# Two-layer hybrid forward pass: SSD, gated linear attention, HGRN and SwiGLU

A Trainium2 kernel in raw Bass, and a series of changes to it. Each change is traced through the code, then its result is given.

The dense projections run as a numbered sequence of weight units: the sync engine loads a unit into one of four `raw` buffers, the scalar engine rounds it into `whi`, a subtraction leaves the remainder in `wlo`, and the tensor engine multiplies high and low parts into one of two bank pairs of `PD`. The semaphores `hi_ready`, `lo_ready`, `unit_done` and `pair_read` count units, and the waits on the last three allow for an offset of `CREDIT`. Between and inside these units the vector and scalar engines evacuate the products and run the convolution, the chunked state-space scan and the two gated recurrences, while the pool makes low parts, masks and constants. Each engine has its own instruction stream, so every hand-over of a buffer rests on a semaphore or a drain. FFN, mixer and output phases follow in the order of the plan, with the residual stream kept in `H`.

## The kernel

This version passes the check below. Parts that the changes do not touch are left out, as marked.

~~~python
from contextlib import ExitStack
import concourse.bass as bass
from concourse import mybir
F = mybir.dt.float32
FR = mybir.dt.float32r
I32 = mybir.dt.int32
ALU = mybir.AluOpType
ACT = mybir.ActivationFunctionType
ds = bass.ds
P = 128
D = 1024
KT = D // P
TP, TS = 512, 32
T = TP + TS
HT = T // 2
CH = 128
NC = TP // CH
TPAD = TP + CH
FF = 2816
FT = FF // P
GROUPS = [(0, 12), (12, 10)]
NXT = 12
HA, PA = 16, 64
COL_Z, COL_XBC, COL_DT, COL_Q, COL_K, COL_V, COL_G, COL_LR = 0, 1024, 2560, 2576, 3088, 3600, 4624, 5648
EPS = 1e-6
TINY = 1e-30
CREDIT = 4
TREE = [64, 32, 16, 8, 4, 2, 1]
LV = len(TREE) + 1
V_F1, V_MIX, V_F2, V_FIN, V_CW, V_CB, V_SN = 0, 16, 32, 48, 56, 104, 116
V_GN, V_HN, V_BG, V_LB = 128, 130, 131, 135
NV = 143
NORM_COL = [V_F1, V_MIX, V_F2, V_F1 + 8, V_MIX + 8, V_F2 + 8, V_FIN]
FIRST = 3
# ... lines 35 to 39 left out
    def ffn(tag):
        for g, (_, nf) in enumerate(GROUPS):
            phase(f"{tag}_up{g}", 2 * nf, KT)
            phase(f"{tag}_down{g}", KT, nf)
# ... lines 44 to 57 left out
def build(nc, a, o):
    phases, unit_rows = dense_plan()
    plan = {name: (u, n, k) for name, u, n, k in phases}
    with ExitStack() as ctx:
        def sem(name):
            return ctx.enter_context(nc.semaphore(name))
# ... lines 64 to 73 left out
        H = place("H", [KT, T], w)
        XH = place("XH", [KT, T], w, FR)
        XL = place("XL", [KT, T], w, FR)
# ... lines 77 to 80 left out
        RS = place("RS", [T], w)
        LR = place("LR", [T], w)
        HSS = at("HSS", [D], w[0])
        SQ = place("SQ", [T], w)
        ACC = place("ACC", [T], w)
# ... lines 86 to 90 left out
        LB = place("LB", [4, KT], w)
        eps = place("eps", [1], w)
        TRI = place("TRI", [P], w)
        MASK = place("MASK", [5, P], w)
# ... lines 95 to 99 left out
        YF = place("YF", [KT, TPAD], w)
        yout = place("yout", [2, D], w)
        w = [free]
        AH = place("AH", [12, T], w, FR)
        AL = place("AL", [12, T], w, FR)
        TG = place("TG", [T], w)
        TU = place("TU", [T], w)
        AV = place("AV", [T], w)
        w = [free]
        DTG = place("DTG", [T], w)
        WGK = place("WGK", [512], w)
        keep_ab = w[0]
        XC = place("XC", [NXT, T], w)
        YH = at("YH", [KT, T], keep_ab, FR)
        keep_sz = w[0]
        SZ = place("SZ", [KT, T], w)
        YL = at("YL", [KT, T], keep_sz, FR)
        ssd0 = w[0]
        XE = [place(f"XE{b}", [T + 6], w) for b in range(2)]
        CV = [place(f"CV{b}", [T + 3], w) for b in range(2)]
        DTW = place("DTW", [8, T], w)
        XLAST = place("XLAST", [P], w)
# ... lines 122 to 124 left out
        DC = LR
        XCC = place("XCC", [NXT, CH], w)
        DCC = place("DCC", [CH], w)
        DCT = place("DCT", [P], w)
        CE = place("CE", [HA], w)
        EE = place("EE", [HA], w)
        DE = place("DE", [HA], w)
        HIO = at("HIO", [KT, P], w[0])
        XD = place("XD", [D], w)
        HSIO = at("HSIO", [KT, P], w[0])
        XDE = place("XDE", [D], w)
        BT = place("BT", [2 * P], w)
        CBM = place("CBM", [2, CH], w)
        LM = place("LM", [4, 4, CH], w)
        EP = place("EP", [KT, CH], w)
        Y = place("Y", [KT, CH], w)
        RY = place("RY", [2, CH], w)
        assert w[0] >= conv_end
        CLST = place("CLST", [P], w)
        HS = place("HS", [D], w)
        DCOL = place("DCOL", [KT], w)
        D16 = place("D16", [1], w)
        SEL = [at(f"SEL{q}", [4, P], raw_at[q] + 8 * P * 4) for q in range(4)]
        SELP = place("SELP", [KT, P], w)
# ... lines 149 to 164 left out
        GM = scan_memory("g_", keep_ab, 2)
        w = [GM["end"]]
        ON = place("ON", [KT, T], w)
        w = [keep_ab]
        GOH = place("GOH", [KT, T], w, FR)
        GOL = place("GOL", [KT, T], w, FR)
        GG = place("GG", [T], w)
        GS = place("GS", [T], w)
        assert w[0] <= GM["end"]
        CM = scan_memory("c_", free, 1)
        w = [CM["end"]]
        COH = place("COH", [KT, T], w, FR)
        COL = place("COL", [KT, T], w, FR)
        PD = ctx.enter_context(nc.psum_tensor("PD", [P, 4, 512], F))
        PM = ctx.enter_context(nc.psum_tensor("PM", [P, 4, 512], F))
        def pair(b):
            return PD[:, 2 * (b % 2):2 * (b % 2) + 2, 0:HT]
        def two(x):
            return x.rearrange("p (s t) -> p s t", s=2)
        def tile(x, m):
            return x[:, ds(m, 1), :].rearrange("p a t -> p (a t)")
        names = """hi_ready lo_ready unit_done pair_read consts_made rows_landed vec_psum vec_ready x_psum h_ready
            xh_ready xl_ready sq_ready acc_done ms_ready rs_ready gate_scaled silu_done act_made ah_ready al_ready
            lowrank_landed lb_in lb_exp small_landed masks_made conv_ready xc_ready z_scaled sz_ready
            dt_abs dt_exp dt_plus dt_log last_rows last_psum last_copied last_stored d_psum selectors
            chunk_copied chunk_turned chunk_dct end_psum end_diff end_exp x_scaled cb_psum cb_masked
            cum_psum cum_diff decay_exp decay_made spread_psum spread_exp y_psum y_gated y_squared y_mean y_rstd
            y_weighted yh_ready yl_ready state_psum state_new h0_psum h0_landed h0_ready hout_psum hout_copied
            hout_stored scan_consts_made st_ready last_taken wg_copied gk_psum pre_act forget_made logs_made b_ready e1_ready
            kd_diff kd_exp kd_ready gk_read v_taken tree_diff tree_exp tree_made turned turned_read level_psum level_placed
            kv_psum s_ready o_psum o_copied o_mean o_rstd o_scaled oh_ready head_out s0_landed sp_stored ss_stored
            g_scaled gs_ready go_made goh_ready gol_ready y_ready yt_psum yt_copied yc_read""".split()
        S = {n: sem(n) for n in names}
# ... lines 198 to 202 left out
        def hold(e, s, value):
            engines[e].wait_ge(s, value)
            if not isinstance(value, int):
                engines[e].sem_inc(passed[e], 1)
        def states_out(e):
            e.wait_ge(S["last_stored"], 32)
            e.wait_ge(S["hout_stored"], 64)
        def loop(e, lo, hi, body):
            if hi - lo >= 2:
                with engines[e].Fori(lo, hi) as i:
                    body(i)
            elif hi - lo == 1:
                body(lo)
        block = ctx.enter_context(nc.Block())
        @block.sync
        def _(sp):
# ... lines 219 to 234 left out
                def body(i):
                    for b in range(4):
                        s = (u0 + b) % 4
                        load(u0 + 4 * i + b, s, view(b, i), k).then_inc(raw_landed[s], 16)
                loop("sp", start, n // 4 if end is None else end, body)
            def ffn(tag, gu, down):
                gu = gu.rearrange("(k p) n -> p k n", p=P)
                for g, (f0, nf) in enumerate(GROUPS):
                    columns(f"{tag}_up{g}", lambda b, i: gu[:, :, ds(i * (2 * P) + ((b % 2) * FF + (f0 + b // 2) * P), P)])
                    dn = down[f0 * P:(f0 + nf) * P, :].rearrange("(k p) n -> p k n", p=P)
                    columns(f"{tag}_down{g}", lambda b, i: dn[:, :, ds(i * (4 * P) + b * P, P)])
# ... lines 246 to 254 left out
            load(u, u % 4, win[:, :, COL_DT:COL_DT + HA], KT, HA, 0).then_inc(raw_landed[u % 4], 16)
            load(u, u % 4, win[:, :, COL_LR:COL_LR + 16], KT, 16, 32).then_inc(S["lowrank_landed"], 16)
            columns("ab_xbc", plain(win, COL_XBC), 0, 1)
            sp.wait_ge(S["h_ready"], 2 * KT)
            sp.dma_start(WGK[32:48, :], a["gla_w_gk"][0]).then_inc(S["small_landed"], 16)
            sp.dma_start(DTW[0:HA, 7, 0:1], a["ssm_dt_bias"].rearrange("o h -> h o")).then_inc(S["small_landed"], 16)
            sp.dma_start(DTW[0:HA, 7, 1:2], a["ssm_a_log"].rearrange("o h -> h o")).then_inc(S["small_landed"], 16)
            sp.dma_start(D16[32:48, 0:1], a["ssm_d"].rearrange("o h -> h o")).then_inc(S["small_landed"], 16)
            ssm = "o b (m e) p n -> (e p) (o b m) n"
            for e in range(2):
# ... lines 265 to 276 left out
            u0 = plan["ab_heads"][0]
            def gla(h):
                for b, col in enumerate([ds(h * P + COL_Q, P), ds(h * P + COL_K, P),
                                         ds(h * (2 * P) + COL_V, P), ds(h * (2 * P) + (COL_V + P), P)]):
# ... lines 281 to 299 left out
        def _(pool):
# ... lines 301 to 314 left out
            for n, hf in enumerate(TREE[2:]):
# ... lines 316 to 322 left out
                pool.affine_select(out=right, in_=right, compare_op=ALU.is_ge, fill=0.0, base=hf - 1,
                                   pattern=[[2 * hf, nodes], [0, hf]], channel_multiplier=-1)
            pool.drain().then_inc(S["masks_made"], 1)
            def clear_selectors():
                pool.memset(SELP[:, :, :], 0.0)
                pool.memset(HS[:, :], 0.0)
            def select_heads(q):
                pool.memset(SEL[q][:, :, :], 0.0)
                pool.drain()
                pool.affine_select(out=SEL[q][:, :, :], in_=SEL[q][:, :, :], compare_op=ALU.not_equal, fill=1.0,
                                   base=-32 - 4 * q, pattern=[[-1, 4], [0, P]], channel_multiplier=1)
            def select_pairs():
                pool.drain()
                halves = SELP[:, :, :].rearrange("p m (e q) -> p m e q", e=2)
                pool.affine_select(out=halves, in_=halves, compare_op=ALU.not_equal, fill=1.0,
                                   base=-32, pattern=[[-2, KT], [-1, 2], [0, PA]], channel_multiplier=1)
                pool.drain().then_inc(S["selectors"], 1)
            def scan_consts(m):
                pool.memset(m["rm"][:, :], 1.0)
                pool.memset(m["att"][:, :, :], 0.0)
                pool.memset(m["ats"][:, :], 0.0)
                pool.memset(m["vw"][:, :, T:TPAD], 0.0)
                pool.memset(m["kd"][:, T:TPAD], 0.0)
                pool.drain()
                pool.memset(m["rm"][:, 0:T:CH], 0.0)
                pool.drain().then_inc(S["scan_consts_made"], 1)
            def lo(u, i, k):
                hold("pool", S["hi_ready"], u + 4 * i + 1)
                pool.tensor_tensor(wlo[u % 2][:, 0:k, :], raw[u % 4][:, 0:k, :],
                                   whi[u % 2][:, 0:k, :].bitcast(F), ALU.subtract).then_inc(S["lo_ready"], 1)
            for name, u0, n, k in phases:
                first = 0
                if name == "ab_xbc":
                    for b in range(NXT):
                        lo(u0 + b, 0, k)
                        if b in (2, 3, 4, 5):
                            select_heads(b - 2)
                        if b == 6:
                            clear_selectors()
                        if b == 7:
                            select_pairs()
                    continue
                if name in ("ab_heads", "c_heads"):
                    lo(u0, 0, k)
                    lo(u0 + 1, 0, k)
                    if name == "ab_heads":
                        pool.wait_ge(S["unit_done"], u0 + CREDIT)
                        states_out(pool)
                        scan_consts(GM)
                    else:
                        pool.wait_ge(S["h_ready"], 5 * KT)
                        scan_consts(CM)
                    lo(u0 + 2, 0, k)
                    lo(u0 + 3, 0, k)
                    first = 1
                def body(i):
                    for b in range(min(4, n)):
                        lo(u0 + b, i, k)
                loop("pool", first, max(n // 4, 1), body)
        @block.scalar
        def _(act):
            A = act.activation
            def logs_set():
                act.preload_act_table_set("natural_log_exp_and_others")
            def hi(ps, i, k):
                hold("act", raw_landed[ps % 4], 16 * i + 16 * (ps // 4 + 1))
                if ps == plan["ab_small"][0]:
                    act.wait_ge(S["lowrank_landed"], 16)
                hold("act", S["unit_done"], 4 * i + (ps - 1 + CREDIT))
                A(whi[ps % 2][:, 0:k, :], raw[ps % 4][:, 0:k, :], ACT.Copy).then_inc(S["hi_ready"], 1)
            def run(name, evac):
                u0, n, k = plan[name]
                steps = max(n // 4, 1)
                def body(i):
                    for b in range(min(4, n)):
                        hi(u0 + b + 2, i, k)
                        evac(i, b)
                loop("act", 0, steps - 1, body)
                i = steps - 1
                for b in range(min(4, n)):
                    ahead = u0 + 4 * i + b + 2
                    if ahead < len(unit_rows):
                        hi(ahead, 0, unit_rows[ahead])
                    evac(i, b)
            def x_out(e, m, final=False):
                hold("act", S["h_ready"], m + (e * KT + 1))
                if not final:
                    A(tile(XH, m), tile(H, m), ACT.Copy, scale=vec[:, ds(m + NORM_COL[e], 1)]).then_inc(S["xh_ready"], 1)
                hold("act", S["acc_done"], m + (9 * e + 1))
                A(SQ[:, :], tile(H, m), ACT.Square).then_inc(S["sq_ready"], 1)
            def rms(e):
                logs_set()
                act.wait_ge(S["ms_ready"], e + 1)
                A(two(LR[:, :]), PM[:, 0:2, 0:HT], ACT.Ln, scale=1.0 / D, bias=eps[:, 0:1])
                act.drain()
                A(RS[:, :], LR[:, :], ACT.Exp, scale=-0.5).then_inc(S["rs_ready"], 1)
            hidden = [0]
            def ffn(tag, e, final=False):
                for g, (f0, nf) in enumerate(GROUPS):
                    base = hidden[0]
                    def up(i, b):
                        if b % 2 == 0:
                            hold("act", S["gate_scaled"], 2 * i + (base + b // 2 + 1))
                            A(TG[:, :], TG[:, :], ACT.Silu).then_inc(S["silu_done"], 1)
                        else:
                            hold("act", S["act_made"], 2 * i + (base + b // 2 + 1))
                            A(tile(AH, 2 * i + b // 2), AV[:, :], ACT.Copy).then_inc(S["ah_ready"], 1)
                    run(f"{tag}_up{g}", up)
                    hidden[0] += nf
                    run(f"{tag}_down{g}", (lambda i, b: x_out(e, 4 * i + b, final)) if g else (lambda i, b: None))
                rms(e)
            act.sem_inc(S["xc_ready"], 2)
            act.wait_ge(S["vec_psum"], 1)
            A(vec[:, 0:P], PM[:, 2, 0:P], ACT.Copy)
            A(vec[:, P:NV], PM[:, 2, P:NV], ACT.Copy)
            A(cst[:, :], PM[:, 2, 2 * P:2 * P + 36], ACT.Copy)
            act.drain().then_inc(S["vec_ready"], 1)
            act.wait_ge(S["lb_in"], 1)
            A(LB[:, 1, :], LB[:, 0, :], ACT.Exp).then_inc(S["lb_exp"], 1)
            for u in range(2):
                act.wait_ge(raw_landed[u], 16)
                A(whi[u][:, 0:KT, :], raw[u][:, 0:KT, :], ACT.Copy).then_inc(S["hi_ready"], 1)
            for m in range(KT):
                x_out(0, m)
            rms(0)
            ffn("l0f1", 1)
            run("ab_small", lambda i, b: None)
            def xbc(i, b):
                hold("act", S["conv_ready"], 4 * i + (b + 1))
                A(XC[:, ds(4 * i + b, 1), 0:TP].rearrange("p a t -> p (a t)"), CV[b % 2][:, 0:TP], ACT.Silu)
                A(XC[:, ds(4 * i + b, 1), TP:T].rearrange("p a t -> p (a t)"), CV[b % 2][:, TP + 3:T + 3], ACT.Silu)
                act.drain().then_inc(S["xc_ready"], 1)
            run("ab_xbc", xbc)
            def dt_exps():
                act.wait_ge(S["dt_abs"], 1)
                A(DTW[0:HA, 2, :], DTW[0:HA, 1, :], ACT.Exp, scale=-1.0)
                A(DTW[0:HA, 7, 2:3], DTW[0:HA, 7, 1:2], ACT.Exp)
                act.drain().then_inc(S["dt_exp"], 1)
            def dt_log():
# ... lines 462 to 472 left out
            def z(i, b):
                hold("act", S["z_scaled"], 4 * i + (b + 1))
                A(tile(SZ, 4 * i + b), tile(SZ, 4 * i + b), ACT.Silu).then_inc(S["sz_ready"], 1)
                {1: dt_exps, 2: small_copies, 3: dt_log}.get(4 * i + b, lambda: None)()
            run("ab_z", z)
# ... lines 478 to 497 left out
            def chunk_norm(c, t0, n=CH):
                hold("act", S["y_mean"], c + 1)
                ry = RY[:, :, :].rearrange("p g t -> p (g t)")
                A(ry, PM[:, 3, 2 * CH:4 * CH], ACT.Ln, scale=2.0 / D, bias=eps[:, 0:1])
                act.drain()
                A(ry, ry, ACT.Exp, scale=-0.5).then_inc(S["y_rstd"], 1)
                hold("act", S["y_weighted"], c + 1)
                A(YH[:, :, ds(t0, n)], Y[:, :, 0:n], ACT.Copy).then_inc(S["yh_ready"], 1)
            def state_rows(k, dst):
                act.wait_ge(S["hout_psum"], k + 1)
# ... lines 508 to 522 left out
            run("ab_outy", lambda i, b: state_rows(1, HSIO) if 4 * i + b == 0 else None)
            def heads(name, nh, m, g0, scale, t0):
                u0 = plan[name][0]
                nv = m["nv"]
# ... lines 527 to 604 left out
                def rstd(j):
                    act.wait_ge(S["o_mean"], j + g0 + 1)
                    A(two(m["rh"][:, :]), PM[:, 2:4, 0:HT], ACT.Ln, scale=1.0 / (nv * P), bias=eps[:, 0:1])
                    act.drain()
                    A(m["rh"][:, :], m["rh"][:, :], ACT.Exp, scale=-0.5).then_inc(S["o_rstd"], 1)
                def out_hi(j):
                    if not gla:
# ... lines 612 to 667 left out
            heads("ab_heads", 4, GM, 0, 1.0 / 16.0, 0)
            def gate(i, b):
                hold("act", S["g_scaled"], 4 * i + (b + 1))
                A(GS[:, :], GG[:, :], ACT.Silu).then_inc(S["gs_ready"], 1)
                hold("act", S["go_made"], 4 * i + (b + 1))
                A(tile(GOH, 4 * i + b), GG[:, :], ACT.Copy).then_inc(S["goh_ready"], 1)
# ... lines 674 to 684 left out
                if c >= 2:
                    act.wait_ge(y_stored[c % 2], 16 * (c // 2))
                A(yout[:, c % 2, :], PM[:, 2 * (c % 2):2 * (c % 2) + 2, :].rearrange("p s t -> p (s t)"), ACT.Copy).then_inc(S["yt_copied"], 1)
        @block.vector
        def _(dve):
            TT, STT, TSC = dve.tensor_tensor, dve.scalar_tensor_tensor, dve.tensor_scalar
            def run(name, evac):
                u0, n, _ = plan[name]
                def body(i):
                    for b in range(min(2, n)):
                        hold("dve", S["unit_done"], 2 * i + (u0 + b + 1 + CREDIT))
                        evac(2 * i + b, u0 + b, b)
                loop("dve", 0, max(n // 2, 1), body)
            def x_out(e, m, final=False):
                if not final:
                    hold("dve", S["xh_ready"], m + (e * KT + 1))
                    STT(tile(XL, m), tile(H, m), vec[:, ds(m + NORM_COL[e], 1)], tile(XH, m).bitcast(F),
                        ALU.mult, ALU.subtract).then_inc(S["xl_ready"], 1)
                hold("dve", S["sq_ready"], m + (e * KT + 1))
                TT(ACC[:, :], ACC[:, :], SQ[:, :], ALU.add)
                dve.drain().then_inc(S["acc_done"], 1)
            def clear_acc():
                dve.memset(ACC[:, :], 0.0)
                dve.drain().then_inc(S["acc_done"], 1)
            def residual(e, scale, with_x, final=False):
                def evac(m, ps, b):
                    STT(two(tile(H, m)), pair(ps), scale, two(tile(H, m)), ALU.mult, ALU.add)
                    dve.drain().then_inc(S["pair_read"], 1)
                    if with_x:
                        dve.sem_inc(S["h_ready"], 1)
                        x_out(e, m, final)
                return evac
            hidden = [0]
            def ffn(tag, e, final=False):
                dve.wait_ge(S["rs_ready"], e)
                for g, (f0, nf) in enumerate(GROUPS):
                    base = hidden[0]
                    def up(u, ps, b):
                        if b == 0:
                            TT(two(TG[:, :]), pair(ps), two(RS[:, :]), ALU.mult).then_inc(S["gate_scaled"], 1)
                            dve.drain().then_inc(S["pair_read"], 1)
                            return
# ... lines 727 to 729 left out
                    def body(i):
                        for b in range(2):
                            hold("dve", S["unit_done"], 2 * i + (u0 + b + 1 + CREDIT))
                            up(None, u0 + b, b)
                        hold("dve", S["silu_done"], i + (base + 1))
                        TT(AV[:, :], TG[:, :], TU[:, :], ALU.mult).then_inc(S["act_made"], 1)
                        dve.drain()
                        hold("dve", S["ah_ready"], i + (base + 1))
                        TT(tile(AL, i), AV[:, :], tile(AH, i).bitcast(F), ALU.subtract).then_inc(S["al_ready"], 1)
                        dve.drain()
                    loop("dve", 0, nf, body)
# ... lines 741 to 745 left out
            dve.wait_ge(S["vec_ready"], 1)
            TT(LB[:, 0, :], vec[:, V_LB:V_LB + KT], vec[:, V_LB:V_LB + KT], ALU.subtract).then_inc(S["lb_in"], 1)
            dve.wait_ge(S["lb_exp"], 1)
            dve.reciprocal(LB[:, 2, :], LB[:, 1, :])
            dve.drain()
# ... lines 751 to 766 left out
            dve.memset(XE[1][:, 0:3], 0.0)
            dve.wait_ge(S["masks_made"], 1)
            dve.wait_ge(S["rs_ready"], 2)
            def small(m, ps, b):
                TT(two(DTG[0:64, :]), pair(ps)[0:64], two(RS[0:64, :]), ALU.mult)
                dve.drain().then_inc(S["pair_read"], 1)
            run("ab_small", small)
            def xbc(m, ps, b):
                e, cv, s0, s1 = XE[b], CV[b], PD[:, 2 * (ps % 2), :], PD[:, 2 * (ps % 2) + 1, :]
                TT(e[:, 3:3 + HT], s0[:, 0:HT], RS[:, 0:HT], ALU.mult)
                TT(e[:, 3 + HT:3 + TP], s1[:, 0:TP - HT], RS[:, HT:TP], ALU.mult)
                TT(e[:, TP + 6:T + 6], s1[:, TP - HT:HT], RS[:, TP:T], ALU.mult)
                dve.tensor_copy(e[:, TP + 3:TP + 6], cst[:, :].rearrange("p (r c) -> p c r", r=3)[:, ds(m, 1), :].rearrange("p a r -> p (a r)"))
                dve.drain().then_inc(S["pair_read"], 1)
                hold("dve", S["xc_ready"], m + 1)
                TSC(cv[:, :], e[:, 0:T + 3], vec[:, ds(m + V_CW, 1)], vec[:, ds(m + V_CB, 1)], ALU.mult, ALU.add)
                for k in range(1, 4):
                    dve.drain()
                    last = STT(cv[:, :], e[:, k:k + T + 3], vec[:, ds(m + (V_CW + NXT * k), 1)], cv[:, :], ALU.mult, ALU.add)
                last.then_inc(S["conv_ready"], 1)
                keep = XLAST[:, 0:6 * NXT].rearrange("p (r c) -> p c r", r=6)[:, ds(m, 1), :].rearrange("p a r -> p (a r)")
                dve.tensor_copy(keep[:, 0:3], e[:, TP:TP + 3])
                dve.tensor_copy(keep[:, 3:6], e[:, T + 3:T + 6])
                dve.drain()
            run("ab_xbc", xbc)
            dve.sem_inc(S["last_rows"], 1)
            def z(m, ps, b):
                TT(two(tile(SZ, m)), pair(ps), two(RS[:, :]), ALU.mult).then_inc(S["z_scaled"], 1)
                dve.drain().then_inc(S["pair_read"], 1)
            d = [DTW[0:HA, n, :] for n in range(7)]
            def dt_abs():
                dve.wait_ge(S["small_landed"], 64)
                TSC(d[0], DTG[0:HA, :], DTW[0:HA, 7, 0:1], None, ALU.add)
                dve.drain()
                STT(d[1], d[0], -1.0, d[0], ALU.mult, ALU.max).then_inc(S["dt_abs"], 1)
            def dt_plus():
                dve.wait_ge(S["dt_exp"], 1)
                TSC(d[3], d[2], 1.0, None, ALU.add).then_inc(S["dt_plus"], 1)
                dve.drain()
                TSC(d[5], d[3], -1.0, None, ALU.add)
# ... lines 807 to 837 left out
                dve.drain()
            between = {0: dt_abs, 2: dt_plus, 3: dt_divide, 4: dt_softplus, 5: dt_cumulated, 6: dt_place}
            u0 = plan["ab_z"][0]
            for m in range(KT):
                dve.wait_ge(S["unit_done"], u0 + m + 1 + CREDIT)
                z(m, u0 + m, m)
                if m in between:
                    between[m]()
            dve.wait_ge(S["sz_ready"], KT)
            dve.wait_ge(S["h0_ready"], 1)
            dve.sem_inc(S["yl_ready"], 1)
            dve.sem_inc(S["state_new"], 1)
            def heads_over(x, n):
# ... lines 851 to 857 left out
            def chunk_body(c, t0, n=CH, before=None, state=HS):
# ... lines 859 to 875 left out
                for q in range(4):
                    hold("dve", S["cum_psum"], 4 * c + (q + 1))
                    TT(LM[:, q], PD[:, q, :].rearrange("p (h t) -> p h t", h=4), heads_over(DCT[:, 32 + 4 * q:36 + 4 * q], CH), ALU.subtract)
                    dve.drain()
                    TSC(LM[:, q], LM[:, q], 0.0, None, ALU.min).then_inc(S["cum_diff"], 1)
                for q in range(4):
                    hold("dve", S["decay_exp"], 4 * c + (q + 1))
# ... lines 883 to 900 left out
            def chunk_norm(c):
                hold("dve", S["y_rstd"], c + 2)
                for g in range(2):
                    TT(Y[:, 4 * g:4 * g + 4, :], Y[:, 4 * g:4 * g + 4, :], RY[:, g, :].unsqueeze(1).broadcast_to([P, 4, CH]), ALU.mult)
                dve.drain()
                TT(Y[:, :, :], Y[:, :, :], heads_over(vec[:, V_SN:V_SN + KT], CH), ALU.mult)
                dve.drain().then_inc(S["y_weighted"], 1)
            def chunk_lo(c, t0, n=CH):
                hold("dve", S["yh_ready"], c + 1)
                TT(YL[:, :, ds(t0, n)], Y[:, :, 0:n], YH[:, :, ds(t0, n)].bitcast(F), ALU.subtract).then_inc(S["yl_ready"], 1)
            chunk_columns(0)
            chunk_body(0, 0)
# ... lines 913 to 915 left out
                chunk_body(c, c * CH, before=(c - 1, c * CH - CH))
            chunk_columns(NC, TS)
            chunk_norm(NC - 1)
            chunk_body(NC, TP, TS, before=(NC - 1, TP - CH), state=HSS)
            chunk_norm(NC)
            chunk_lo(NC, TP, TS)
            run("ab_outy", residual(1, 1.0, False))
            def heads(name, nh, m, g0, weights, first):
                u0 = plan[name][0]
                nv = m["nv"]
                gla = nv == 2
                b_ = m["bw"]
                def q_of(j):
# ... lines 929 to 931 left out
                def units(h, b):
                    dve.wait_ge(S["unit_done"], 4 * h + (u0 + b + 1 + CREDIT))
                    if b == 1 and h >= 2:
                        dve.wait_ge(S["o_mean"], h - 2 + g0 + 1)
                    TT(two(m["st"][:, b, :]), pair(u0 + b), two(RS[:, :]), ALU.mult).then_inc(S["st_ready"], 1)
                    dve.drain().then_inc(S["pair_read"], 1)
                def pre(j):
                    dve.wait_ge(S["pre_act"], j + g0 + 1)
                    if gla:
                        STT(m["gw"][:, :], m["gw"][:, :], 0.0, m["e1"][:, :], ALU.min, ALU.subtract)
                    else:
                        TSC(m["gw"][:, :], k_of(j), LB[:, 3, j:j + 1], LB[:, 2, j:j + 1], ALU.mult, ALU.add)
                        dve.drain()
                        TSC(b_[:, :], m["gw"][:, :], 2.0 ** -60, None, ALU.max)
                        TSC(m["e1"][:, :], m["gw"][:, :], TINY, 2.0 ** 60, ALU.max, ALU.mult)
                        dve.drain()
                        TSC(m["e1"][:, :], m["e1"][:, :], 1.0, None, ALU.min)
                        dve.drain().then_inc(S["forget_made"], 1)
                        TT(q_of(j), q_of(j), m["st"][:, 0, :], ALU.mult)
                        TSC(k_of(j), m["gw"][:, :], -1.0, 1.0, ALU.mult, ALU.add)
                        dve.drain()
                def cumulate(j):
                    if not gla:
                        dve.wait_ge(S["logs_made"], j + 1)
                        TT(m["gw"][:, :], b_[:, :], m["e1"][:, :], ALU.add)
                    dve.drain()
                    dve.tensor_tensor_scan(b_[:, :], m["rm"][:, :], m["gw"][:, :], 0.0, ALU.mult, ALU.add).then_inc(S["b_ready"], 1)
                    dve.drain()
                def end_diffs(j):
                    bc = b_[:, 0:TP].rearrange("p (c t) -> p c t", c=NC)
                    TT(m["kd"][:, 0:TP].rearrange("p (c t) -> p c t", c=NC), bc[:, :, CH - 1:CH].broadcast_to([P, NC, CH]), bc, ALU.subtract)
                    TT(m["kd"][:, TP:T], b_[:, T - 1:T].broadcast_to([P, TS]), b_[:, TP:T], ALU.subtract)
                    dve.drain().then_inc(S["kd_diff"], 1)
                def diffs(lo, up):
                    for n in range(lo, up):
                        hf = TREE[n]
                        t = TP if n < 2 else T
                        bn = b_[:, 0:t].rearrange("p (n s r) -> p n s r", s=2, r=hf)
                        xn = m["xl"][:, n, 0:t].rearrange("p (n s r) -> p n s r", s=2, r=hf)
                        mid = bn[:, :, 0, hf - 1:hf].broadcast_to([P, t // (2 * hf), hf])
                        TT(xn[:, :, 0, :], mid, bn[:, :, 0, :], ALU.subtract)
                        TT(xn[:, :, 1, :], bn[:, :, 1, :], mid, ALU.subtract)
                        dve.drain().then_inc(S["tree_diff"], 1)
                def decayed(j):
                    dve.wait_ge(S["e1_ready"], j + g0 + 1)
                    TT(m["qe"][:, j % 2, :], m["e1"][:, :], q_of(j), ALU.mult)
                    dve.tensor_copy(m["et"][:, 0:NC], m["e1"][:, CH - 1:TP:CH])
                    dve.tensor_copy(m["et"][:, NC:NC + 1], m["e1"][:, T - 1:T])
                    dve.wait_ge(S["kd_exp"], j + g0 + 1)
                    TT(m["kd"][:, 0:T], m["kd"][:, 0:T], k_of(j), ALU.mult)
                    dve.drain().then_inc(S["kd_ready"], 1)
                def products(j, lo, up):
                    for n in range(lo, up):
                        hf = TREE[n]
                        t = TP if n < 2 else T
                        dve.wait_ge(S["tree_exp"], (LV - 1) * (j + g0) + (n + 1))
                        xn = m["xl"][:, n, 0:t].rearrange("p (n s r) -> p n s r", s=2, r=hf)
                        for s, y in ((0, k_of(j)), (1, q_of(j))):
                            yn = y[:, 0:t].rearrange("p (n s r) -> p n s r", s=2, r=hf)
                            TT(xn[:, :, s, :], xn[:, :, s, :], yn[:, :, s, :], ALU.mult)
                        dve.drain().then_inc(S["tree_made"], 1)
                def out_gate(j):
                    if not gla:
                        dve.wait_ge(S["last_taken"], j + 1)
                        TT(m["gs"][:, :], m["gn"][:, :], m["st"][:, 3, :], ALU.mult)
                        dve.drain()
                def levels(j):
                    for n in range(LV):
                        dve.wait_ge(S["level_psum"], LV * (j + g0) + (n + 1))
                        src = PM[:, n % 2, :].rearrange("p (c t) -> p c t", c=NC)
                        if n == 0:
                            dve.tensor_copy(m["att"][0:64, :, 64:128], src[0:64, :, 64:128])
                        elif n == 1:
                            for e in range(2):
                                dve.tensor_copy(m["att"][64 * e:64 * e + 32, :, 64 * e + 32:64 * e + 64],
                                                src[64 * e:64 * e + 32, :, 64 * e + 32:64 * e + 64])
                        else:
                            mk = MASK[:, n - 2, :] if n < LV - 1 else ident[:, :]
                            dve.copy_predicated(m["att"][:, :, :], mk.bitcast(I32).unsqueeze(1).broadcast_to([P, NC, CH]), src)
                            dve.copy_predicated(m["ats"][0:TS, :], mk[0:TS, 0:TS].bitcast(I32), PM[0:TS, 2 + n % 2, 0:TS])
                        dve.drain().then_inc(S["level_placed"], 1)
# ... lines 1013 to 1027 left out
                def out(j):
                    dve.wait_ge(S["o_rstd"], j + g0 + 1)
                    for v in range(nv):
                        dst = ON[:, 2 * j + v, :] if gla else m["o"][:, v, :]
                        STT(dst, m["o"][:, v, :], vec[:, weights + v:weights + v + 1], m["rh"][:, :], ALU.mult, ALU.mult)
                    if gla:
                        dve.drain().then_inc(S["head_out"], 1)
                        return
                    dve.drain()
                    TT(m["o"][:, 0, :], m["o"][:, 0, :], m["gs"][:, :], ALU.mult).then_inc(S["o_scaled"], 1)
                    dve.drain()
                def out_lo(j):
                    if not gla:
                        dve.wait_ge(S["oh_ready"], j + 1)
                        TT(COL[:, j, :], m["o"][:, 0, :], COH[:, j, :].bitcast(F), ALU.subtract)
                        dve.drain().then_inc(S["head_out"], 1)
                units(0, 0)
                units(0, 1)
                pre(0)
                dve.wait_ge(S["scan_consts_made"], first)
                cumulate(0)
                units(0, 2)
                end_diffs(0)
                diffs(0, 4)
                units(0, 3)
                diffs(4, LV - 1)
                decayed(0)
                for h in range(1, nh):
                    units(h, 0)
                    products(h - 1, 0, 5)
                    units(h, 1)
                    products(h - 1, 5, LV - 1)
                    if h >= 2:
                        out(h - 2)
                    pre(h)
                    cumulate(h)
                    if h >= 2:
                        out_lo(h - 2)
                    out_gate(h - 1)
                    units(h, 2)
                    levels(h - 1)
                    states(h - 1)
                    end_diffs(h)
                    diffs(0, 4)
                    units(h, 3)
                    diffs(4, LV - 1)
                    decayed(h)
                out(nh - 2)
                products(nh - 1, 0, LV - 1)
                out_lo(nh - 2)
                out_gate(nh - 1)
                levels(nh - 1)
# ... lines 1080 to 1087 left out
            heads("ab_heads", 4, GM, 0, V_GN, 1)
            def gate(m, ps, b):
                TT(two(GG[:, :]), pair(ps), two(RS[:, :]), ALU.mult).then_inc(S["g_scaled"], 1)
                dve.drain().then_inc(S["pair_read"], 1)
                hold("dve", S["gs_ready"], m + 1)
                TT(GG[:, :], GS[:, :], tile(ON, m), ALU.mult).then_inc(S["go_made"], 1)
                dve.drain()
                hold("dve", S["goh_ready"], m + 1)
                TT(tile(GOL, m), GG[:, :], tile(GOH, m).bitcast(F), ALU.subtract)
                dve.drain().then_inc(S["gol_ready"], 1)
            run("ab_g", gate)
            clear_acc()
            run("ab_outo", residual(2, 1.0, True))
            ffn("l0f2", 3)
            ffn("l1f1", 4)
            dve.wait_ge(S["rs_ready"], 5)
            heads("c_heads", 8, CM, 4, V_HN, 2)
            clear_acc()
            run("c_out", residual(5, 1.0, True))
            ffn("l1f2", 6, final=True)
            dve.wait_ge(S["rs_ready"], 7)
            dve.memset(YF[:, :, T:TPAD], 0.0)
            for m in range(KT):
                STT(YF[:, m, 0:T], H[:, m, :], vec[:, V_FIN + m:V_FIN + m + 1], RS[:, :], ALU.mult, ALU.mult)
            dve.drain().then_inc(S["y_ready"], 1)
        @block.tensor
        def _(pe):
            mm = pe.matmul
            def unit(ps, i, k, rh, rl, before=None):
                hold("pe", S["lo_ready"], 2 * i + (ps + 1 + CREDIT))
                hold("pe", S["pair_read"], 2 * i + (ps - 1 + CREDIT))
                for r in range(k):
                    for p, (wt, x) in enumerate(((whi, rh), (whi, rl), (wlo, rh))):
                        if before:
                            before(p, r)
                        for s in range(2):
                            last = mm(PD[:, 2 * (ps % 2) + s, 0:HT], wt[ps % 2][:, r, :], x[:, r, s * HT:(s + 1) * HT],
                                      start=(p == 0 and r == 0), stop=(p == 2 and r == k - 1))
                last.then_inc(S["unit_done"], 1)
            def run(name, rh, rl, before=None, after_first=None):
                u0, n, k = plan[name]
                unit(u0, 0, k, rh, rl, before)
                if after_first:
                    after_first()
                if n > 1:
                    unit(u0 + 1, 0, k, rh, rl)
                    run_rest(name, rh, rl)
            def run_rest(name, rh, rl):
                u0, n, k = plan[name]
                loop("pe", 1, n // 2, lambda i: (unit(u0, i, k, rh, rl), unit(u0 + 1, i, k, rh, rl)))
            def unit_rows(ps, r0, r1, k, rh, rl):
                if r0 == 0:
                    pe.wait_ge(S["lo_ready"], ps + 1 + CREDIT)
                    pe.wait_ge(S["pair_read"], ps - 1 + CREDIT)
                for r in range(r0, r1):
                    for p, (wt, x) in enumerate(((whi, rh), (whi, rl), (wlo, rh))):
# ... lines 1144 to 1146 left out
                if r1 == k:
                    last.then_inc(S["unit_done"], 1)
            def parts_of(hs, ls, hbase, lbase):
                def before(p, r):
# ... lines 1151 to 1161 left out
            def ffn(tag, e):
                for g, (_, nf) in enumerate(GROUPS):
                    if g == 0:
                        run(f"{tag}_up{g}", XH, XL, x_parts(e), lambda: mean_square(e))
                    else:
                        run(f"{tag}_up{g}", XH, XL)
                    run(f"{tag}_down{g}", AH, AL, parts_of(S["ah_ready"], S["al_ready"], hidden[0], hidden[0]))
                    hidden[0] += nf
# ... lines 1170 to 1178 left out
            for m in range(KT):
# ... lines 1180 to 1182 left out
                for c in range(NC):
                    pe.transpose(PM[:, b, c * P:(c + 1) * P], xin[:, c, m * P:(m + 1) * P], ident[:, :])
                mm(PM[:, b + 1, 0:TS], xin[0:TS, NC, m * P:(m + 1) * P], ident[0:TS, 0:TS], start=True, stop=True).then_inc(S["x_psum"], 1)
            ffn("l0f1", 0)
            run("ab_small", XH, XL, x_parts(1), lambda: mean_square(1))
# ... lines 1188 to 1192 left out
            def ssd_inputs():
                pe.wait_ge(S["last_rows"], 1)
                pe.transpose(PM[:, 2, 0:P], XLAST[:, :], ident[:, :]).then_inc(S["last_psum"], 1)
                pe.wait_ge(S["selectors"], 1)
                pe.wait_ge(S["small_landed"], 64)
                for m in range(KT):
                    last = mm(PM[:, 3, m:m + 1], SELP[32:48, m, :], D16[32:48, 0:1], start=True, stop=True)
# ... lines 1200 to 1302 left out
                def products(j):
                    pe.wait_ge(S["level_placed"], LV * (j + g0) + LV)
                    per = 4 // nv
                    for c in range(NC + 1):
                        last = mm(PM[:, c // per, (c % per) * nv * P:(c % per + 1) * nv * P], kt[:, c, :], vt[:, c, :], start=True, stop=True)
                    last.then_inc(S["kv_psum"], 1)
# ... lines 1309 to 1382 left out
INPUTS = ["x_prompt", "x_sample", "state_ssm", "state_conv", "state_gla", "state_hgrn", "norm_ffn1", "ffn1_w_gu",
# ... lines 1384 to 1386 left out
OUTPUTS = [("y_p", (1, 512, 1024)), ("y_s", (1, 32, 1024)),
           ("ssm_p", (1, 1, 16, 64, 128)), ("conv_p", (1, 1, 3, 1536)), ("gla_p", (1, 1, 4, 128, 256)), ("hgrn_p", (1, 1, 8, 128, 128)),
           ("ssm_s", (1, 1, 16, 64, 128)), ("conv_s", (1, 1, 3, 1536)), ("gla_s", (1, 1, 4, 128, 256)), ("hgrn_s", (1, 1, 8, 128, 128))]
def kernel(**inputs):
# ... lines 1391 to 1395 left out
    for name in INPUTS:
        x = np.ascontiguousarray(inputs[name])
        arrays["in_" + name] = x
        a[name] = nc.dram_tensor("in_" + name, x.shape, F, kind="ExternalInput").ap()
    for name, shape in OUTPUTS:
        o[name] = nc.dram_tensor("out_" + name, shape, F, kind="ExternalOutput").ap()
# ... lines 1402 to 1405 left out
~~~

## The check

Each version is built for the chip and then run in the instruction-level simulator with its race detector on. The run must end, and the outputs must be finite and agree with the reference within bounds. A version can fail by a data race (a PSUM bank conflict among them), a semaphore race, a deadlock, NaN or inf, wrong values, a read of memory that it has not written, or a refusal by the build. The simulator fills memory that was never written with NaN and refuses most reads of bytes that still belong to an earlier tile.

## Change 1, to the kernel above

This one passes the check and is taken as given; some later changes start from it.

~~~diff
--- before.py
+++ after.py
@@ -688,6 +688,10 @@
         @block.vector
         def _(dve):
             TT, STT, TSC = dve.tensor_tensor, dve.scalar_tensor_tensor, dve.tensor_scalar
+            def lo(u):
+                dve.wait_ge(S["hi_ready"], u + 1)
+                TT(wlo[u % 2][:, 0:KT, :], raw[u % 4][:, 0:KT, :],
+                   whi[u % 2][:, 0:KT, :].bitcast(F), ALU.subtract).then_inc(S["lo_ready"], 1)
             def run(name, evac):
                 u0, n, _ = plan[name]
                 def body(i):
@@ -695,6 +699,13 @@
                         hold("dve", S["unit_done"], 2 * i + (u0 + b + 1 + CREDIT))
                         evac(2 * i + b, u0 + b, b)
                 loop("dve", 0, max(n // 2, 1), body)
+            def run_low(name, evac, count):
+                u0, n, _ = plan[name]
+                for m in range(n):
+                    dve.wait_ge(S["unit_done"], u0 + m + 1 + CREDIT)
+                    evac(m, u0 + m, m % 2)
+                    if m < count:
+                        lo(u0 + m + 2)
             def x_out(e, m, final=False):
                 if not final:
                     hold("dve", S["xh_ready"], m + (e * KT + 1))
~~~

## Change 2, on top of change 1

~~~diff
--- before.py
+++ after.py
@@ -350,21 +350,23 @@
                 hold("pool", S["hi_ready"], u + 4 * i + 1)
                 pool.tensor_tensor(wlo[u % 2][:, 0:k, :], raw[u % 4][:, 0:k, :],
                                    whi[u % 2][:, 0:k, :].bitcast(F), ALU.subtract).then_inc(S["lo_ready"], 1)
+            MIXERS = (("ab_small", "ab_outo"), ("c_heads", "c_out"))
+            def of_vector(u):
+                return any(plan[f][0] + 2 <= u < plan[l][0] + plan[l][1] for f, l in MIXERS)
             for name, u0, n, k in phases:
                 first = 0
                 if name == "ab_xbc":
-                    for b in range(NXT):
-                        lo(u0 + b, 0, k)
-                        if b in (2, 3, 4, 5):
-                            select_heads(b - 2)
-                        if b == 6:
-                            clear_selectors()
-                        if b == 7:
-                            select_pairs()
+                    lo(u0, 0, k)
+                    for q in range(4):
+                        pool.wait_ge(S["unit_done"], u0 + 2 * q + CREDIT)
+                        select_heads(q)
+                    clear_selectors()
+                    select_pairs()
                     continue
                 if name in ("ab_heads", "c_heads"):
-                    lo(u0, 0, k)
-                    lo(u0 + 1, 0, k)
+                    if name == "c_heads":
+                        lo(u0, 0, k)
+                        lo(u0 + 1, 0, k)
                     if name == "ab_heads":
                         pool.wait_ge(S["unit_done"], u0 + CREDIT)
                         states_out(pool)
@@ -372,9 +374,11 @@
                     else:
                         pool.wait_ge(S["h_ready"], 5 * KT)
                         scan_consts(CM)
-                    lo(u0 + 2, 0, k)
-                    lo(u0 + 3, 0, k)
-                    first = 1
+                    continue
+                if of_vector(u0 + n - 1):
+                    continue
+                if u0 and of_vector(u0 - 1):
+                    pool.wait_ge(S["lo_ready"], u0 + CREDIT)
                 def body(i):
                     for b in range(min(4, n)):
                         lo(u0 + b, i, k)
@@ -781,7 +785,8 @@
             def small(m, ps, b):
                 TT(two(DTG[0:64, :]), pair(ps)[0:64], two(RS[0:64, :]), ALU.mult)
                 dve.drain().then_inc(S["pair_read"], 1)
-            run("ab_small", small)
+            dve.wait_ge(S["lo_ready"], plan["ab_small"][0] + 2 + CREDIT)
+            run_low("ab_small", small, 1)
             def xbc(m, ps, b):
                 e, cv, s0, s1 = XE[b], CV[b], PD[:, 2 * (ps % 2), :], PD[:, 2 * (ps % 2) + 1, :]
                 TT(e[:, 3:3 + HT], s0[:, 0:HT], RS[:, 0:HT], ALU.mult)
@@ -799,7 +804,7 @@
                 dve.tensor_copy(keep[:, 0:3], e[:, TP:TP + 3])
                 dve.tensor_copy(keep[:, 3:6], e[:, T + 3:T + 6])
                 dve.drain()
-            run("ab_xbc", xbc)
+            run_low("ab_xbc", xbc, NXT)
             dve.sem_inc(S["last_rows"], 1)
             def z(m, ps, b):
                 TT(two(tile(SZ, m)), pair(ps), two(RS[:, :]), ALU.mult).then_inc(S["z_scaled"], 1)
@@ -852,6 +857,7 @@
             for m in range(KT):
                 dve.wait_ge(S["unit_done"], u0 + m + 1 + CREDIT)
                 z(m, u0 + m, m)
+                lo(u0 + m + 2)
                 if m in between:
                     between[m]()
             dve.wait_ge(S["sz_ready"], KT)
@@ -930,7 +936,7 @@
             chunk_body(NC, TP, TS, before=(NC - 1, TP - CH), state=HSS)
             chunk_norm(NC)
             chunk_lo(NC, TP, TS)
-            run("ab_outy", residual(1, 1.0, False))
+            run_low("ab_outy", residual(1, 1.0, False), KT)
             def heads(name, nh, m, g0, weights, first):
                 u0 = plan[name][0]
                 nv = m["nv"]
@@ -1052,8 +1058,12 @@
                         dve.wait_ge(S["oh_ready"], j + 1)
                         TT(COL[:, j, :], m["o"][:, 0, :], COH[:, j, :].bitcast(F), ALU.subtract)
                         dve.drain().then_inc(S["head_out"], 1)
+                if not gla:
+                    dve.wait_ge(S["lo_ready"], u0 + 2 + CREDIT)
                 units(0, 0)
+                lo(u0 + 2)
                 units(0, 1)
+                lo(u0 + 3)
                 pre(0)
                 dve.wait_ge(S["scan_consts_made"], first)
                 cumulate(0)
@@ -1076,12 +1086,15 @@
                         out_lo(h - 2)
                     out_gate(h - 1)
                     units(h, 2)
+                    lo(u0 + 4 * h + 4)
                     levels(h - 1)
                     states(h - 1)
                     end_diffs(h)
                     diffs(0, 4)
                     units(h, 3)
-                    diffs(4, LV - 1)
+                    diffs(4, 6)
+                    lo(u0 + 4 * h + 5)
+                    diffs(6, LV - 1)
                     decayed(h)
                 out(nh - 2)
                 products(nh - 1, 0, LV - 1)
@@ -1106,15 +1119,15 @@
                 hold("dve", S["goh_ready"], m + 1)
                 TT(tile(GOL, m), GG[:, :], tile(GOH, m).bitcast(F), ALU.subtract)
                 dve.drain().then_inc(S["gol_ready"], 1)
-            run("ab_g", gate)
+            run_low("ab_g", gate, KT)
             clear_acc()
-            run("ab_outo", residual(2, 1.0, True))
+            run_low("ab_outo", residual(2, 1.0, True), KT - 2)
             ffn("l0f2", 3)
             ffn("l1f1", 4)
             dve.wait_ge(S["rs_ready"], 5)
             heads("c_heads", 8, CM, 4, V_HN, 2)
             clear_acc()
-            run("c_out", residual(5, 1.0, True))
+            run_low("c_out", residual(5, 1.0, True), KT - 2)
             ffn("l1f2", 6, final=True)
             dve.wait_ge(S["rs_ready"], 7)
             dve.memset(YF[:, :, T:TPAD], 0.0)
~~~

The change moves the low-part subtraction of the mixer phases' units from the pool to the vector engine and respaces the pool's selector work. Two things are to be checked: whether `lo_ready` passes between the two engines with the units in order, and whether the calls of `lo` in `heads` cover every unit that `of_vector` takes from the pool, each before `units` waits for it.

The pool raises `lo_ready` for the one unit of `ab_small` and the first of `ab_xbc`. The vector engine waits for `plan["ab_small"][0] + 2 + CREDIT` before its first `lo`. The pool's first FFN unit after the mixer stands behind `pool.wait_ge(S["lo_ready"], u0 + CREDIT)`. The count changes engine in unit order.

Let u0 be the first unit of `ab_heads`. `run_low("ab_outy", residual(1, 1.0, False), KT)` supplies u0 and u0 + 1. Before the loop over `h` stand only `lo(u0 + 2)` and `lo(u0 + 3)`, so `lo_ready` reaches u0 + 4 + CREDIT. No call names units u0 + 4 to u0 + 7.

At `h` = 1, `units(h, 0)` waits for `unit_done` at u0 + 5 + CREDIT. The tensor engine's unit u0 + 4 waits for `lo_ready` at u0 + 5 + CREDIT. The vector engine's next call, `lo(u0 + 4 * h + 4)`, lies behind its own wait. The pool left `ab_heads`, `ab_g` and `ab_outo` by `continue` and waits for `lo_ready` at u0 + 32 + CREDIT, 28 short. Neither raiser of `lo_ready` can move, and the circle is closed.

Verdict: it deadlocks.

Result: the version deadlocked.

~~~text
DeadlockException: Deadlock detected!
simulate(): machine quiescent with 10 timeline(s) still parked — deadlock:
  Core 0: DVE waits for PE, PE waits for PL, PL waits for DVE.
  The program has branches, so an instruction said to be still to come may never run.
  Core 0: DVE is stuck at I-5393 (TensorTensor, kernel.py:953): unit_done (Sem102) is 97 and must be >= 98. PE I-10224 (Matmult, kernel.py:1148) would add 1, but comes 48 instructions after I-10176, where PE is stuck; 103 more instructions would add to it.
  Core 0: PE is stuck at I-10176 (EventSemaphore, just before kernel.py:1148): lo_ready (Sem101) is 97 and must be >= 98. PL I-1526 (TensorTensor, kernel.py:351) would add 1, but comes 4 instructions after I-1516, where PL is stuck; 91 more instructions would add to it.
[cut]
~~~

## Change 3, on top of change 1

~~~diff
--- before.py
+++ after.py
@@ -350,21 +350,23 @@
                 hold("pool", S["hi_ready"], u + 4 * i + 1)
                 pool.tensor_tensor(wlo[u % 2][:, 0:k, :], raw[u % 4][:, 0:k, :],
                                    whi[u % 2][:, 0:k, :].bitcast(F), ALU.subtract).then_inc(S["lo_ready"], 1)
+            MIXERS = (("ab_small", "ab_outo"), ("c_heads", "c_out"))
+            def of_vector(u):
+                return any(plan[f][0] + 2 <= u < plan[l][0] + plan[l][1] for f, l in MIXERS)
             for name, u0, n, k in phases:
                 first = 0
                 if name == "ab_xbc":
-                    for b in range(NXT):
-                        lo(u0 + b, 0, k)
-                        if b in (2, 3, 4, 5):
-                            select_heads(b - 2)
-                        if b == 6:
-                            clear_selectors()
-                        if b == 7:
-                            select_pairs()
+                    lo(u0, 0, k)
+                    for q in range(4):
+                        pool.wait_ge(S["unit_done"], u0 + 2 * q + CREDIT)
+                        select_heads(q)
+                    clear_selectors()
+                    select_pairs()
                     continue
                 if name in ("ab_heads", "c_heads"):
-                    lo(u0, 0, k)
-                    lo(u0 + 1, 0, k)
+                    if name == "c_heads":
+                        lo(u0, 0, k)
+                        lo(u0 + 1, 0, k)
                     if name == "ab_heads":
                         pool.wait_ge(S["unit_done"], u0 + CREDIT)
                         states_out(pool)
@@ -372,9 +374,11 @@
                     else:
                         pool.wait_ge(S["h_ready"], 5 * KT)
                         scan_consts(CM)
-                    lo(u0 + 2, 0, k)
-                    lo(u0 + 3, 0, k)
-                    first = 1
+                    continue
+                if of_vector(u0 + n - 1):
+                    continue
+                if u0 and of_vector(u0 - 1):
+                    pool.wait_ge(S["lo_ready"], u0 + CREDIT)
                 def body(i):
                     for b in range(min(4, n)):
                         lo(u0 + b, i, k)
@@ -781,7 +785,8 @@
             def small(m, ps, b):
                 TT(two(DTG[0:64, :]), pair(ps)[0:64], two(RS[0:64, :]), ALU.mult)
                 dve.drain().then_inc(S["pair_read"], 1)
-            run("ab_small", small)
+            dve.wait_ge(S["lo_ready"], plan["ab_small"][0] + 2 + CREDIT)
+            run_low("ab_small", small, 1)
             def xbc(m, ps, b):
                 e, cv, s0, s1 = XE[b], CV[b], PD[:, 2 * (ps % 2), :], PD[:, 2 * (ps % 2) + 1, :]
                 TT(e[:, 3:3 + HT], s0[:, 0:HT], RS[:, 0:HT], ALU.mult)
@@ -799,7 +804,7 @@
                 dve.tensor_copy(keep[:, 0:3], e[:, TP:TP + 3])
                 dve.tensor_copy(keep[:, 3:6], e[:, T + 3:T + 6])
                 dve.drain()
-            run("ab_xbc", xbc)
+            run_low("ab_xbc", xbc, NXT)
             dve.sem_inc(S["last_rows"], 1)
             def z(m, ps, b):
                 TT(two(tile(SZ, m)), pair(ps), two(RS[:, :]), ALU.mult).then_inc(S["z_scaled"], 1)
@@ -852,6 +857,7 @@
             for m in range(KT):
                 dve.wait_ge(S["unit_done"], u0 + m + 1 + CREDIT)
                 z(m, u0 + m, m)
+                lo(u0 + m + 2)
                 if m in between:
                     between[m]()
             dve.wait_ge(S["sz_ready"], KT)
@@ -930,7 +936,7 @@
             chunk_body(NC, TP, TS, before=(NC - 1, TP - CH), state=HSS)
             chunk_norm(NC)
             chunk_lo(NC, TP, TS)
-            run("ab_outy", residual(1, 1.0, False))
+            run_low("ab_outy", residual(1, 1.0, False), KT)
             def heads(name, nh, m, g0, weights, first):
                 u0 = plan[name][0]
                 nv = m["nv"]
@@ -1052,22 +1058,32 @@
                         dve.wait_ge(S["oh_ready"], j + 1)
                         TT(COL[:, j, :], m["o"][:, 0, :], COH[:, j, :].bitcast(F), ALU.subtract)
                         dve.drain().then_inc(S["head_out"], 1)
+                if not gla:
+                    dve.wait_ge(S["lo_ready"], u0 + 2 + CREDIT)
                 units(0, 0)
+                lo(u0 + 2)
                 units(0, 1)
+                lo(u0 + 3)
                 pre(0)
                 dve.wait_ge(S["scan_consts_made"], first)
                 cumulate(0)
                 units(0, 2)
                 end_diffs(0)
+                lo(u0 + 4)
                 diffs(0, 4)
                 units(0, 3)
-                diffs(4, LV - 1)
+                diffs(4, 6)
+                lo(u0 + 5)
+                diffs(6, LV - 1)
                 decayed(0)
                 for h in range(1, nh):
                     units(h, 0)
-                    products(h - 1, 0, 5)
+                    products(h - 1, 0, 2)
+                    lo(u0 + 4 * h + 2)
+                    products(h - 1, 2, 5)
                     units(h, 1)
                     products(h - 1, 5, LV - 1)
+                    lo(u0 + 4 * h + 3)
                     if h >= 2:
                         out(h - 2)
                     pre(h)
@@ -1076,12 +1092,15 @@
                         out_lo(h - 2)
                     out_gate(h - 1)
                     units(h, 2)
+                    lo(u0 + 4 * h + 4)
                     levels(h - 1)
                     states(h - 1)
                     end_diffs(h)
                     diffs(0, 4)
                     units(h, 3)
-                    diffs(4, LV - 1)
+                    diffs(4, 6)
+                    lo(u0 + 4 * h + 5)
+                    diffs(6, LV - 1)
                     decayed(h)
                 out(nh - 2)
                 products(nh - 1, 0, LV - 1)
~~~

The change moves the mixer units' low-part subtraction from the pool to the vector engine, with calls of `lo` spread through `heads`. Two things are to be checked: whether each `lo` in `heads` follows the `unit_done` wait that frees its `wlo` buffer, and whether every unit of `ab_g`, `ab_outo` and `c_out` that the pool skips has its `lo` on the vector engine.

`lo(u)` overwrites `wlo[u % 2]`, which the tensor engine last read in unit u - 2. Before the loop in `heads`, the calls for u0 + 2 to u0 + 5 follow `units(0, 0)` to `units(0, 3)` in turn. Inside it, the calls for u0 + 4h + 2 to u0 + 4h + 5 follow `units(h, 0)` to `units(h, 3)`. Each `units(h, b)` waits for `unit_done` of unit u0 + 4h + b, exactly two units back, so every buffer is free.

For `ab_g`, `ab_outo` and `c_out` the pool takes `if of_vector(u0 + n - 1):` and continues. Let g be the first unit of `ab_g`. At `h` = 3 `heads` supplies g and g + 1, so `lo_ready` stands at g + 2 + CREDIT. `run("ab_g", gate)` holds and evacuates, and neither `run` nor `gate` calls `lo`.

After two rows, the vector engine at `i` = 1 holds for `unit_done` at g + 3 + CREDIT. The tensor engine's unit g + 2 holds for `lo_ready` at g + 3 + CREDIT. The pool waits for `lo_ready` at g + 16 + CREDIT, 14 short. All three wait on one another. `ab_outo` and `c_out` have the same gap, but `ab_g` comes first.

Verdict: it deadlocks.

Result: the version deadlocked.

~~~text
DeadlockException: Deadlock detected!
simulate(): machine quiescent with 8 timeline(s) still parked — deadlock:
  Core 0: PE waits for PL, PL waits for DVE, DVE waits for PE.
  The program has branches, so an instruction said to be still to come may never run.
  Core 0: PE is stuck at I-11323 (EventSemaphore, just before kernel.py:1154): lo_ready (Sem101) is 111 and must be >= 112. PL I-1526 (TensorTensor, kernel.py:351) would add 1, but comes 4 instructions after I-1516, where PL is stuck; 81 more instructions would add to it.
  Core 0: PL is stuck at I-1516 (RegisterMove, just after kernel.py:347): lo_ready (Sem101) is 111 and must be >= 125. DVE I-6398 (TensorTensor, kernel.py:697) would add 1, but comes 234 instructions after I-5882, where DVE is stuck; 81 more instructions would add to it.
[cut]
~~~

## Change 4, on top of change 1

This one passes the check and is taken as given; later changes start from it.

~~~diff
--- before.py
+++ after.py
@@ -350,21 +350,23 @@
                 hold("pool", S["hi_ready"], u + 4 * i + 1)
                 pool.tensor_tensor(wlo[u % 2][:, 0:k, :], raw[u % 4][:, 0:k, :],
                                    whi[u % 2][:, 0:k, :].bitcast(F), ALU.subtract).then_inc(S["lo_ready"], 1)
+            MIXERS = (("ab_small", "ab_outo"), ("c_heads", "c_out"))
+            def of_vector(u):
+                return any(plan[f][0] + 2 <= u < plan[l][0] + plan[l][1] for f, l in MIXERS)
             for name, u0, n, k in phases:
                 first = 0
                 if name == "ab_xbc":
-                    for b in range(NXT):
-                        lo(u0 + b, 0, k)
-                        if b in (2, 3, 4, 5):
-                            select_heads(b - 2)
-                        if b == 6:
-                            clear_selectors()
-                        if b == 7:
-                            select_pairs()
+                    lo(u0, 0, k)
+                    for q in range(4):
+                        pool.wait_ge(S["unit_done"], u0 + 2 * q + CREDIT)
+                        select_heads(q)
+                    clear_selectors()
+                    select_pairs()
                     continue
                 if name in ("ab_heads", "c_heads"):
-                    lo(u0, 0, k)
-                    lo(u0 + 1, 0, k)
+                    if name == "c_heads":
+                        lo(u0, 0, k)
+                        lo(u0 + 1, 0, k)
                     if name == "ab_heads":
                         pool.wait_ge(S["unit_done"], u0 + CREDIT)
                         states_out(pool)
@@ -372,9 +374,11 @@
                     else:
                         pool.wait_ge(S["h_ready"], 5 * KT)
                         scan_consts(CM)
-                    lo(u0 + 2, 0, k)
-                    lo(u0 + 3, 0, k)
-                    first = 1
+                    continue
+                if of_vector(u0 + n - 1):
+                    continue
+                if u0 and of_vector(u0 - 1):
+                    pool.wait_ge(S["lo_ready"], u0 + CREDIT)
                 def body(i):
                     for b in range(min(4, n)):
                         lo(u0 + b, i, k)
@@ -781,7 +785,8 @@
             def small(m, ps, b):
                 TT(two(DTG[0:64, :]), pair(ps)[0:64], two(RS[0:64, :]), ALU.mult)
                 dve.drain().then_inc(S["pair_read"], 1)
-            run("ab_small", small)
+            dve.wait_ge(S["lo_ready"], plan["ab_small"][0] + 2 + CREDIT)
+            run_low("ab_small", small, 1)
             def xbc(m, ps, b):
                 e, cv, s0, s1 = XE[b], CV[b], PD[:, 2 * (ps % 2), :], PD[:, 2 * (ps % 2) + 1, :]
                 TT(e[:, 3:3 + HT], s0[:, 0:HT], RS[:, 0:HT], ALU.mult)
@@ -799,7 +804,7 @@
                 dve.tensor_copy(keep[:, 0:3], e[:, TP:TP + 3])
                 dve.tensor_copy(keep[:, 3:6], e[:, T + 3:T + 6])
                 dve.drain()
-            run("ab_xbc", xbc)
+            run_low("ab_xbc", xbc, NXT)
             dve.sem_inc(S["last_rows"], 1)
             def z(m, ps, b):
                 TT(two(tile(SZ, m)), pair(ps), two(RS[:, :]), ALU.mult).then_inc(S["z_scaled"], 1)
@@ -852,6 +857,7 @@
             for m in range(KT):
                 dve.wait_ge(S["unit_done"], u0 + m + 1 + CREDIT)
                 z(m, u0 + m, m)
+                lo(u0 + m + 2)
                 if m in between:
                     between[m]()
             dve.wait_ge(S["sz_ready"], KT)
@@ -930,7 +936,7 @@
             chunk_body(NC, TP, TS, before=(NC - 1, TP - CH), state=HSS)
             chunk_norm(NC)
             chunk_lo(NC, TP, TS)
-            run("ab_outy", residual(1, 1.0, False))
+            run_low("ab_outy", residual(1, 1.0, False), KT)
             def heads(name, nh, m, g0, weights, first):
                 u0 = plan[name][0]
                 nv = m["nv"]
@@ -1052,22 +1058,32 @@
                         dve.wait_ge(S["oh_ready"], j + 1)
                         TT(COL[:, j, :], m["o"][:, 0, :], COH[:, j, :].bitcast(F), ALU.subtract)
                         dve.drain().then_inc(S["head_out"], 1)
+                if not gla:
+                    dve.wait_ge(S["lo_ready"], u0 + 2 + CREDIT)
                 units(0, 0)
+                lo(u0 + 2)
                 units(0, 1)
+                lo(u0 + 3)
                 pre(0)
                 dve.wait_ge(S["scan_consts_made"], first)
                 cumulate(0)
                 units(0, 2)
                 end_diffs(0)
+                lo(u0 + 4)
                 diffs(0, 4)
                 units(0, 3)
-                diffs(4, LV - 1)
+                diffs(4, 6)
+                lo(u0 + 5)
+                diffs(6, LV - 1)
                 decayed(0)
                 for h in range(1, nh):
                     units(h, 0)
-                    products(h - 1, 0, 5)
+                    products(h - 1, 0, 2)
+                    lo(u0 + 4 * h + 2)
+                    products(h - 1, 2, 5)
                     units(h, 1)
                     products(h - 1, 5, LV - 1)
+                    lo(u0 + 4 * h + 3)
                     if h >= 2:
                         out(h - 2)
                     pre(h)
@@ -1076,12 +1092,15 @@
                         out_lo(h - 2)
                     out_gate(h - 1)
                     units(h, 2)
+                    lo(u0 + 4 * h + 4)
                     levels(h - 1)
                     states(h - 1)
                     end_diffs(h)
                     diffs(0, 4)
                     units(h, 3)
-                    diffs(4, LV - 1)
+                    diffs(4, 6)
+                    lo(u0 + 4 * h + 5)
+                    diffs(6, LV - 1)
                     decayed(h)
                 out(nh - 2)
                 products(nh - 1, 0, LV - 1)
@@ -1106,15 +1125,15 @@
                 hold("dve", S["goh_ready"], m + 1)
                 TT(tile(GOL, m), GG[:, :], tile(GOH, m).bitcast(F), ALU.subtract)
                 dve.drain().then_inc(S["gol_ready"], 1)
-            run("ab_g", gate)
+            run_low("ab_g", gate, KT)
             clear_acc()
-            run("ab_outo", residual(2, 1.0, True))
+            run_low("ab_outo", residual(2, 1.0, True), KT - 2)
             ffn("l0f2", 3)
             ffn("l1f1", 4)
             dve.wait_ge(S["rs_ready"], 5)
             heads("c_heads", 8, CM, 4, V_HN, 2)
             clear_acc()
-            run("c_out", residual(5, 1.0, True))
+            run_low("c_out", residual(5, 1.0, True), KT - 2)
             ffn("l1f2", 6, final=True)
             dve.wait_ge(S["rs_ready"], 7)
             dve.memset(YF[:, :, T:TPAD], 0.0)
~~~

## Change 5, on top of change 4

~~~diff
--- before.py
+++ after.py
@@ -185,7 +185,7 @@
             return x[:, ds(m, 1), :].rearrange("p a t -> p (a t)")
         names = """hi_ready lo_ready unit_done pair_read consts_made rows_landed vec_psum vec_ready x_psum h_ready
             xh_ready xl_ready sq_ready acc_done ms_ready rs_ready gate_scaled silu_done act_made ah_ready al_ready
-            lowrank_landed lb_in lb_exp small_landed masks_made conv_ready xc_ready z_scaled sz_ready
+            lowrank_landed lb_in lb_exp small_landed masks_made row_placed first_tap conv_ready z_scaled sz_ready
             dt_abs dt_exp dt_plus dt_log last_rows last_psum last_copied last_stored d_psum selectors
             chunk_copied chunk_turned chunk_dct end_psum end_diff end_exp x_scaled cb_psum cb_masked
             cum_psum cum_diff decay_exp decay_made spread_psum spread_exp y_psum y_gated y_squared y_mean y_rstd
@@ -435,7 +435,6 @@
                     hidden[0] += nf
                     run(f"{tag}_down{g}", (lambda i, b: x_out(e, 4 * i + b, final)) if g else (lambda i, b: None))
                 rms(e)
-            act.sem_inc(S["xc_ready"], 2)
             act.wait_ge(S["vec_psum"], 1)
             A(vec[:, 0:P], PM[:, 2, 0:P], ACT.Copy)
             A(vec[:, P:NV], PM[:, 2, P:NV], ACT.Copy)
@@ -451,12 +450,22 @@
             rms(0)
             ffn("l0f1", 1)
             run("ab_small", lambda i, b: None)
-            def xbc(i, b):
-                hold("act", S["conv_ready"], 4 * i + (b + 1))
-                A(XC[:, ds(4 * i + b, 1), 0:TP].rearrange("p a t -> p (a t)"), CV[b % 2][:, 0:TP], ACT.Silu)
-                A(XC[:, ds(4 * i + b, 1), TP:T].rearrange("p a t -> p (a t)"), CV[b % 2][:, TP + 3:T + 3], ACT.Silu)
-                act.drain().then_inc(S["xc_ready"], 1)
-            run("ab_xbc", xbc)
+            def first_tap(m):
+                act.wait_ge(S["row_placed"], m + 1)
+                act.drain()
+                A(CV[m % 2][:, :], XE[m % 2][:, 0:T + 3], ACT.Identity, scale=vec[:, V_CW + m:V_CW + m + 1],
+                  bias=vec[:, V_CB + m:V_CB + m + 1]).then_inc(S["first_tap"], 1)
+            def conv_silu(m):
+                act.wait_ge(S["conv_ready"], m + 1)
+                A(XC[:, m, 0:TP], CV[m % 2][:, 0:TP], ACT.Silu)
+                A(XC[:, m, TP:T], CV[m % 2][:, TP + 3:T + 3], ACT.Silu)
+            u0 = plan["ab_xbc"][0]
+            for m in range(NXT):
+                hi(u0 + m + 2, 0, KT)
+                first_tap(m)
+                if m:
+                    conv_silu(m - 1)
+            conv_silu(NXT - 1)
             def dt_exps():
                 act.wait_ge(S["dt_abs"], 1)
                 A(DTW[0:HA, 2, :], DTW[0:HA, 1, :], ACT.Exp, scale=-1.0)
@@ -794,17 +803,20 @@
                 TT(e[:, TP + 6:T + 6], s1[:, TP - HT:HT], RS[:, TP:T], ALU.mult)
                 dve.tensor_copy(e[:, TP + 3:TP + 6], cst[:, :].rearrange("p (r c) -> p c r", r=3)[:, ds(m, 1), :].rearrange("p a r -> p (a r)"))
                 dve.drain().then_inc(S["pair_read"], 1)
-                hold("dve", S["xc_ready"], m + 1)
-                TSC(cv[:, :], e[:, 0:T + 3], vec[:, ds(m + V_CW, 1)], vec[:, ds(m + V_CB, 1)], ALU.mult, ALU.add)
+                dve.sem_inc(S["row_placed"], 1)
+                if m < NXT:
+                    lo(ps + 2)
+                hold("dve", S["first_tap"], m + 1)
                 for k in range(1, 4):
-                    dve.drain()
                     last = STT(cv[:, :], e[:, k:k + T + 3], vec[:, ds(m + (V_CW + NXT * k), 1)], cv[:, :], ALU.mult, ALU.add)
+                    if k < 3:
+                        dve.drain()
                 last.then_inc(S["conv_ready"], 1)
                 keep = XLAST[:, 0:6 * NXT].rearrange("p (r c) -> p c r", r=6)[:, ds(m, 1), :].rearrange("p a r -> p (a r)")
                 dve.tensor_copy(keep[:, 0:3], e[:, TP:TP + 3])
                 dve.tensor_copy(keep[:, 3:6], e[:, T + 3:T + 6])
                 dve.drain()
-            run_low("ab_xbc", xbc, NXT)
+            run_low("ab_xbc", xbc, 0)
             dve.sem_inc(S["last_rows"], 1)
             def z(m, ps, b):
                 TT(two(tile(SZ, m)), pair(ps), two(RS[:, :]), ALU.mult).then_inc(S["z_scaled"], 1)
~~~

The change moves the convolution's first tap to the scalar engine, runs `conv_silu` one row behind, and replaces `xc_ready` with `row_placed` and `first_tap`. Two things are to be checked: whether `CV` and `XE` are rewritten only after their last readers on both engines have finished, and whether every later reader of `XC` is ordered after `conv_silu` without `xc_ready`.

`CV[m % 2]` is rewritten by `first_tap(m)`. Its previous readers are `conv_silu(m - 2)`, issued one iteration earlier, and the vector engine's taps of row m - 2. That `conv_silu` waited for `conv_ready` at m - 1, which closes the taps. The `act.drain()` before the Identity closes the Silu reads: the Trainium skill's PSUM page says a drain waits until the engine is fully idle. The vector taps of row m hold for `first_tap` at m + 1, behind that drain. `XE[m % 2]` is rewritten two rows later; its scalar reader finished before that hold passed, and its vector readers finished at the drain ending the row.

`conv_silu` writes `XC` with no increment. On the scalar queue `ab_z` follows, touching `SZ`, and at row 1 `dt_exps` ends in `act.drain().then_inc(S["dt_exp"], 1)`. Later scalar readers stand behind that drain, and the vector engine waits for `dt_exp`, then for `sz_ready` at `KT`, before its chunks. The removed `xc_ready` began at 2 and was waited for up to 12, so it covered only ten rows and guarded `CV`. The ordering of `XC` did not rest on it.

Verdict: it passes the check.

Result: the version passed the check.
